# A change to a kernel

A Trainium2 kernel in raw Bass. Each change is traced through the code before it is run; then its result is given, and at the end why.

## The inputs

From the reference program:

~~~python
D_MODEL = 1024
BATCH = 1
SEQ = 256
DEPTH = 2
N_MIXERS = 2
N_ATTN_LAYERS = (DEPTH + 1) // 2
N_HGRN_LAYERS = DEPTH // 2
ATT_HEADS = 16
ATT_HEAD_DIM = 64
ATT_KV_HEADS = 2
Q_LORA_RANK = 256
IDX_HEADS = 8
IDX_DIM = 128
INDEX_TOPK = 256
Q_BLOCK = 128
ATT_KV_DIM = ATT_KV_HEADS * ATT_HEAD_DIM
ATT_IN_DIM = Q_LORA_RANK + 2 * ATT_KV_DIM + IDX_DIM + IDX_HEADS
HGRN_EXPAND = 128
HGRN_HEADS = D_MODEL // HGRN_EXPAND
HGRN_F_DIM = HGRN_HEADS * HGRN_EXPAND
HGRN_V_DIM = D_MODEL // HGRN_HEADS
HGRN_CHUNK = 64
HGRN_IN_DIM = 2 * HGRN_F_DIM + D_MODEL + D_MODEL
D_FF = -(-8 * D_MODEL // (3 * 256)) * 256
ROPE_THETA = 500000.0
ATT_ROT_DIM = ATT_HEAD_DIM // 4
IDX_ROT_DIM = IDX_DIM // 4
DEEPNORM_ALPHA = (2 * DEPTH) ** 0.25
DEEPNORM_BETA = (8 * DEPTH) ** -0.25
LN_EPS = 1e-5
RMS_EPS = 1e-6
DEPTH_2 = 1
CHUNK = 64
GLA_HEADS = 4
GLA_DK = 128
GLA_DV = 256
GLA_LOWRANK = 16
GLA_GATE_TEMP = 16.0
MLA_HEADS = 8
MLA_Q_LORA = 384
MLA_KV_LORA = 256
MLA_NOPE = 128
def setup_inputs(seed=0):
    out = dict(first_inputs(seed))
    for name, value in second_inputs(seed + 1).items():
        if name != "x":
            out[name + "_2"] = value
    return out
def setup_inputs(seed=0):
    import zlib
    import numpy as np
    out = dict(_drawn_inputs(seed))
    spreads = {}
    factors = {'att_g_cq': 7.5,
     'att_g_ik': 7.673,
     'att_b_ik': 8.0,
     'hgrn_g_norm': 7.647,
     'gla_norm_2': 27.536,
     'q_norm_2': 8.0,
     'kv_norm_2': 8.0,
     'b_gate_2': 8.0,
     'post_mix_norm_2': 3.307,
     'pre_ffn_norm_2': 3.423,
     'post_ffn_norm_2': 17.106,
     'b_a2_2': 3.976}
    for name, (base, spread) in spreads.items():
        noise = np.random.default_rng([zlib.crc32(name.encode()), seed]).standard_normal(out[name].shape)
        drawn = base * np.exp(spread * noise) if base else spread * noise
        out[name] = __import__('jax').numpy.asarray(drawn.astype(out[name].dtype))
    for name, factor in factors.items():
        out[name] = (out[name] * factor).astype(out[name].dtype)
    return out
~~~

## The kernel

This version passes the check below. Parts that the changes do not touch are left out, as marked.

~~~python
import math
import numpy as np
import concourse.bass as bass
from concourse import mybir
from contextlib import ExitStack
F32 = mybir.dt.float32
F32R = mybir.dt.float32r
BF16 = mybir.dt.bfloat16
I32 = mybir.dt.int32
ALU = mybir.AluOpType
ACT = mybir.ActivationFunctionType
AX = mybir.AxisListType
T = 256
D = 1024
P = 128
KD = D // P
# ... lines 17 to 20 left out
HEADS, HD, KVH = 16, 64, 2
IH, ID = 8, 128
TOPK = min(256, T // 4)
ROT, IROT = HD // 4 // 2, ID // 4 // 2
# ... lines 25 to 36 left out
IW = ID + IH
RING = 6
TW = 2048
class Signal:
    def __init__(self, sem):
        self.sem, self.n, self.read = sem, 0, {}
    def up(self, k=1):
        self.n += k
        return k
    def now(self):
        return self.n
    def due(self, engine, k=1):
        self.read[id(engine)] = self.read.get(id(engine), 0) + k
        return self.read[id(engine)]
# ... lines 51 to 54 left out
def weight_tiles(A):
    tiles, marks = [], {}
    def mark(name):
        marks[name] = len(tiles)
    def rows(w, a, b):
        return w[a * P:b * P].reshape(b - a, P, -1).transpose(1, 0, 2).reshape(P, -1)
    def columns(w, a, n):
        tiles.append(w.reshape(KD, P, -1)[:, :, a:a + n].transpose(1, 0, 2).reshape(P, -1))
# ... lines 63 to 66 left out
    def row_blocks(name, w):
        mark(name)
        for j in range(w.shape[0] // (2 * P)):
            tiles.append(rows(w, 2 * j, 2 * j + 2))
    def ffn(name, gate, up, down):
        mark(name)
        both = np.stack([gate.reshape(KD, P, NF // 2, 256), up.reshape(KD, P, NF // 2, 256)], axis=3)
        for p in range(NF // 2):
            for h in range(2):
                tiles.append(both[4 * h:4 * h + 4, :, p].transpose(1, 0, 2, 3).reshape(P, -1))
# ... lines 77 to 80 left out
    tiles.append(np.concatenate([keys, np.zeros((P, TW - KD * IW), keys.dtype)], axis=1))
    tiles.append(rows(A["att_w_iq"][0], 0, 2))
    columns(w_att, 256, 256)
    tiles.append(rows(A["att_w_uq"][0], 0, 2))
# ... lines 85 to 109 left out
    def padded(x):
        return np.concatenate([x, np.zeros((P, TW - x.shape[1]), x.dtype)], axis=1)
    tiles.append(padded(np.concatenate(
        [uq[k, :, :, MN + x * HR:MN + (x + 1) * HR].reshape(P, -1) for k in range(KQ) for x in range(2)], axis=1)))
    for j in range(2):
        tiles.append(padded(np.concatenate([uq[k, :, 4 * j:4 * j + 4, 0:MN].reshape(P, -1) for k in range(KQ)], axis=1)))
    mark("ukv")
    for j in range(2):
        tiles.append(A["w_ukv_2"][0].reshape(2, P, -1)[:, :, j * 1024:(j + 1) * 1024].transpose(1, 0, 2).reshape(P, -1))
# ... lines 119 to 122 left out
    return np.stack(tiles), marks
# ... lines 124 to 132 left out
def build(nc, A, out, marks):
    ctx = ExitStack()
    with ctx:
        def sb(name, shape, dt=F32):
            return ctx.enter_context(nc.sbuf_tensor(name, shape, dt))
        def sem(name):
            return ctx.enter_context(nc.semaphore(name))
        wh = sb("wh", [P, RING, TW], F32R)
        with nc.sbuf_tensor("stage", [P, RING, TW], F32) as stage:
            pass
        wl = sb("wl", [P, RING, TW], F32R)
        x_res = sb("x_res", [P, 2, D])
        xh = sb("xh", [P, KD, T], F32R)
# ... lines 146 to 156 left out
        trig = sb("trig", [P, 2, 2, 24])
# ... lines 158 to 162 left out
        with nc.sbuf_tensor("arena", [P, ARENA], F32) as arena:
# ... lines 164 to 190 left out
        x_raw = cut(0, KD, T)
# ... lines 192 to 197 left out
        kit, kis = cut(16288, T), cut(16544, 2, P)
        tmp = cut(16800, 4, 256)
# ... lines 200 to 225 left out
        lat, kx = cut(14752, 5, T), cut(17312, 2, 2, P)
        tmp2 = cut(13728, 4, T)
        rp = cut(14752, 4, 2 * T)
# ... lines 229 to 235 stand in the diff
        def signals(names):
            return [Signal(sem(n)) for n in names.split()]
        consts, reduced, xt_ps, xt_done, xh_done, x_ready, nh_done, nx_ready = signals(
            "consts reduced xt_ps xt_done xh_done x_ready nh_done nx_ready")
        gains_in = sem("gains_in")
        y0_ps, var_ready, rs_ready, xn_ready, x2_ready, h2_ready = signals(
            "y0_ps var_ready rs_ready xn_ready x2_ready h2_ready")
# ... lines 243 to 249 stand in the diff
        ki_var, ki_rstd, cq_ready, kd_ready, kt_ps, kt_ready = signals(
            "ki_var ki_rstd cq_ready kd_ready kt_ps kt_ready")
        iq_rot, iqt_ps, iqt_done, ix_ps, relu_done, q_copied, taken, best = signals(
# ... lines 253 to 265 left out
        FIRST = dict(marks)
# ... lines 267 to 269 left out
        tiles = range(FIRST["end"])
        KQ = QL2 // P
        HR = MR // 2
        come = [16 * (n // RING + 1) for n in tiles]
        def load(sp, n):
            if n >= RING:
                sp.wait_ge(used, n - RING + 1)
            if n == 1:
                sp.dma_start(stage[:, 1, 0:KD * IW], A["tiles"][1, :, 0:KD * IW]).then_inc(stage_in[1], 16)
                return
            sp.dma_start(stage[:, ring(n), :], A["tiles"][n]).then_inc(stage_in[ring(n)], 16)
        def ring(n):
            return n % RING
        def hi(act, n):
            act.wait_ge(stage_in[ring(n)], come[n])
            part = slice(0, KD * IW if n == 1 else TW)
            nc.scalar.activation(wh[:, ring(n), part], stage[:, ring(n), part], ACT.Copy).then_inc(hi_done, 1)
        def lo(pool, n):
            pool.wait_ge(hi_done, n + 1)
            nc.gpsimd.tensor_tensor(wl[:, ring(n), :], stage[:, ring(n), :], wh[:, ring(n), :].bitcast(F32),
                                    ALU.subtract).then_inc(lo_done, 1)
        his = [1]
        def hi_until(act, n):
            while his[0] <= min(n, len(tiles) - 1):
                hi(act, his[0])
                his[0] += 1
        V = nc.vector
        mm = nc.tensor.matmul
        def mm3(out_, lhs, rhs, start, stop, skip=False):
            (lh, ll), (rh, rl) = lhs, rhs
            mm(out_, lh, rh, start=start, stop=False, skip_group_check=skip)
            mm(out_, lh, rl, start=False, stop=False, skip_group_check=skip)
# ... lines 302 to 308 stand in the diff
            low_ready(pe, n)
            s = ring(n)
            for m, c in enumerate(m_cols):
                for k in range(kt):
# ... lines 313 to 315 left out
                    last = mm3(ps[:, b + m // 2, m % 2 * T:(m % 2 + 1) * T],
                               (wh[:, s, o:o + P], wl[:, s, o:o + P]), (xh[:, x0 + k, :], xl[:, x0 + k, :]),
# ... lines 318 to 321 left out
        def tile_b(pe, n, outs, kt=KD, width=256, cols=256, done=True, fresh=None):
            low_ready(pe, n)
            s = ring(n)
            for t, c, out_ in outs:
                x = slice(t * P, (t + 1) * P)
                for k in range(kt):
# ... lines 328 to 330 left out
                    last = mm3(out_, (xh[:, k, x], xl[:, k, x]),
                               (wh[:, s, o:o + cols], wl[:, s, o:o + cols]), k == 0, k == kt - 1)
# ... lines 333 to 335 left out
        def rows_t(pe, n, t, bank, k_hi, k_lo, start, stop, src=None, halves=(0, 1)):
            low_ready(pe, n)
            s, x = ring(n), slice(t * P, (t + 1) * P)
            high, low = src or (xh, xl)
            for c in halves:
                for k in range(2):
                    o = k * D + c * 512
                    last = mm3(ps[:, bank + c, :], (high[:, k_hi + k, x], low[:, k_lo + k, x]),
                               (wh[:, s, o:o + 512], wl[:, s, o:o + 512]), start and k == 0, stop and k == 1, skip=True)
# ... lines 345 to 374 left out
        def setup_act2(act):
            act.wait_ge(reduced.sem, reduced.due(act))
            nc.scalar.activation(trig[:, :, :, :].rearrange("p c t f -> p (c t f)"),
# ... lines 378 to 385 left out
        def step(dve, ins):
            ins.then_inc(dve_step.sem, dve_step.up())
            dve.wait_ge(dve_step.sem, dve_step.now())
        def reduce_angles(dve, x, n, y, width):
            for c in range(2):
                cols = slice(c * width, (c + 1) * width)
# ... lines 392 to 394 left out
            for part in TURN:
                step(dve, V.scalar_tensor_tensor(out=y if part is TURN[-1] else x, in0=n, scalar=-part, in1=x,
                                                 op0=ALU.mult, op1=ALU.add))
            step(dve, V.tensor_scalar(y[:, 0:width], y[:, 0:width], math.pi / 2, None, ALU.add))
            return V.tensor_scalar(x, y, 3.1415925, -3.1415925, ALU.min, ALU.max)
        def first_low(n, c):
# ... lines 401 to 414 stand in the diff
            dve.wait_ge(c_in, 16)
            f24 = tmp[:, 0, 0:2]
            step(dve, V.tensor_copy(f24, pos_i))
# ... lines 418 to 473 left out
        def two(x, c):
            return x[:, 2 * c:2 * c + 2, :]
        def bank2(b):
            return ps[:, b, :].rearrange("p (k t) -> p k t", k=2)
        def bank4(b):
# ... lines 479 to 497 stand in the diff
            ).then_inc(x_ready.sem, x_ready.up())
        def rope(engine, step, done, scratch, x, cs, heads, half):
            cos, sin = (cs[c].unsqueeze(1).to_broadcast([P, heads, half]) for c in range(2))
            lo_, up = x[:, :, 0:half], x[:, :, half:2 * half]
            m = [scratch[:, j, 0:heads * half].rearrange("p (h f) -> p h f", h=heads) for j in range(4)]
            engine.tensor_tensor(m[0], lo_, cos, ALU.mult)
            engine.tensor_tensor(m[1], up, sin, ALU.mult)
            engine.tensor_tensor(m[2], up, cos, ALU.mult)
            engine.tensor_tensor(m[3], lo_, sin, ALU.mult).then_inc(step.sem, step.up())
# ... lines 507 to 510 left out
        def rope_ps(dve, done, x, cos, sin, half, to, m_ps, m_sb, scale=None):
            lo_, up = x[..., 0:half], x[..., half:2 * half]
            def times(out_, y, c):
                if scale is None:
                    return V.tensor_tensor(out_, y, c, ALU.mult)
                return V.scalar_tensor_tensor(out=out_, in0=y, scalar=scale, in1=c, op0=ALU.mult, op1=ALU.mult)
            times(m_ps[0], lo_, cos)
            times(m_sb[0], up, sin)
            times(m_ps[1], up, cos)
            step(dve, times(m_sb[1], lo_, sin))
            V.tensor_tensor(to[..., 0:half], m_ps[0], m_sb[0], ALU.subtract)
            V.tensor_tensor(to[..., half:2 * half], m_ps[1], m_sb[1], ALU.add).then_inc(done.sem, done.up())
        def cs_q(t):
            return trig[:, 0, t, 0:ROT], trig[:, 1, t, 0:ROT]
        def cs_i(t):
            return trig[:, 0, t, ROT:24], trig[:, 1, t, ROT:24]
        def heads_of(b, f):
            return ps[:, b:b + 2, :].rearrange("p b (h f) -> p (b h) f", f=f)
        def keep_warm(bank, count):
            for _ in range(count):
                mm(ps[:, bank, 0:P], ident[:], ident[:], start=True, stop=True)
        CQ_BANK = (0, 3)
# ... lines 533 to 544 stand in the diff
            last.then_inc(used, 1)
            low_ready(pe, 1)
            for t in range(2):
                x = slice(t * P, (t + 1) * P)
                for k in range(KD):
                    o = k * IW
                    last = mm3(ps[:, 1, t * T:t * T + IW], (xh[:, k, x], xl[:, k, x]),
                               (wh[:, 1, o:o + IW], wl[:, 1, o:o + IW]), k == 0, k == KD - 1)
            last.then_inc(used, 1)
            def query(n, t, bank):
                low_ready(pe, n)
                s, x = ring(n), slice(t * P, (t + 1) * P)
                for c in range(2):
                    for k in range(2):
                        o = k * D + c * 512
                        last = mm3(ps[:, bank[c], :], (hh[:, 20 + k, x], hl[:, k, x]),
                                   (wh[:, s, o:o + 512], wl[:, s, o:o + 512]), k == 0, k == 1)
                return last
            def index_turn(t):
                pe.wait_ge(iq_done.sem, iq_done.due(pe))
                for h in range(IH):
                    last = nc.tensor.transpose(ps[:, 4 + 2 * t + h // 4, h % 4 * P:(h % 4 + 1) * P],
                                               iq[:, t, h * P:(h + 1) * P], ident[:])
                    if h % 4 == 3:
                        last.then_inc(iqt_ps.sem, iqt_ps.up())
            def keys_part(t, ks):
                x = slice(t * P, (t + 1) * P)
                for k in ks:
                    o = k * 256
                    last = mm3(ps[:, 2, t * T:(t + 1) * T], (xh[:, k, x], xl[:, k, x]),
                               (wh[:, 3, o:o + T], wl[:, 3, o:o + T]), k == 0, k == KD - 1)
                return last
            def weigh(t, bank, width):
                pe.wait_ge(dw_ready.sem, dw_ready.due(pe))
                for h in range(IH):
                    if h % (2 if t else 4) == 0:
                        pe.wait_ge(relu_done.sem, relu_done.due(pe))
# ... lines 582 to 602 stand in the diff
                if h % 4 == 0:
                    pe.wait_ge(iqt_done.sem, iqt_done.due(pe))
                last = mm(ps[:, late[h // 2], h % 2 * T:(h % 2 + 1) * T], iqt[:, h, P:T], kit, start=True, stop=True)
                if h % 2:
                    last.then_inc(ix_ps.sem, ix_ps.up())
            index_turn(0)
            weigh(1, 0, T)
            pe.wait_ge(iqt_done.sem, iqt_done.due(pe, 2))
            for h in range(IH):
# ... lines 612 to 619 stand in the diff
            query(4, 1, (6, 7)).then_inc(used, 1)
            pe.wait_ge(kd_ready.sem, kd_ready.due(pe, 2 * KVH))
            for gr in range(KVH):
# ... lines 623 to 656 left out
            pe.wait_ge(x_ready.sem, x_ready.due(pe, 2))
# ... lines 658 to 664 left out
        def attend_pe(pe, pairs, logits, weighted, warm=0):
            def value(i):
                pe.wait_ge(pts_done.sem, pts_done.due(pe))
                if i >= 2:
                    pe.wait_ge(x_ready.sem, x_ready.due(pe))
# ... lines 670 to 674 left out
            keep_warm(7, warm)
# ... lines 676 to 691 left out
        def attend_act(act, pairs, scale, outputs):
            def exps(i):
                act.wait_ge(nmx_ready.sem, nmx_ready.due(act))
                for e in range(2):
                    for t, (c0, c1) in enumerate(((0, P), (P, 3 * P))):
                        at = 8 + 8 * (i % 2) + 2 * e + t
                        x = lg[i % 3][:, e, c0:c1]
                        ins = nc.scalar.activation(x, x, ACT.Exp, bias=small[:, at + 4:at + 5], scale=scale,
                                                   accum_out=small[:, 16 + at:17 + at])
                ins.then_inc(p_ready.sem, p_ready.up())
            exps(0)
            exps(1)
            for i in range(pairs):
                act.wait_ge(pt_ps.sem, pt_ps.due(act))
                nc.scalar.activation(pts[:, i % 2, :, :], ps[:, 4:6, 0:3 * P], ACT.Copy
# ... lines 707 to 714 left out
        def attend_dve(dve, pairs, scale, bias, outputs):
# ... lines 716 to 732 left out
            def normalised(i):
# ... lines 734 to 737 left out
                for e in range(2):
                    for t, (c0, c1) in enumerate(((0, P), (P, 3 * P))):
                        x = lg[i % 3][:, e, c0:c1]
                        w = at + 4 + 2 * e + t
                        ins = V.tensor_scalar(x, x, small[:, w:w + 1], None, ALU.mult)
                ins.then_inc(pn_ready.sem, pn_ready.up())
# ... lines 744 to 757 left out
        def dsa_act(act):
# ... lines 759 to 761 left out
            for k in range(2):
                last = nc.scalar.activation(hh[:, 20 + k, :], ps[:, CQ_BANK[k], 0:T], ACT.Copy, scale=gt[:, 44 + k:45 + k])
            last.then_inc(cqh_done.sem, cqh_done.up())
            hi_until(act, 3)
# ... lines 766 to 772 left out
            act.wait_ge(ki_var.sem, ki_var.due(act))
            nc.scalar.activation(small[:, 66:70:2], small[:, 61:65:2], ACT.Ln, bias=eps[:, 0:1]
            ).then_inc(act_step.sem, act_step.up())
# ... lines 776 to 789 stand in the diff
                                     heads_of(4 + 2 * t, P)[:, :, 2 * IROT:], ACT.Copy, scale=small[:, 4 + t:5 + t]
                ).then_inc(iq_done.sem, iq_done.up())
            def index_turned(t):
                for b in range(2):
                    act.wait_ge(iqt_ps.sem, iqt_ps.due(act))
                    nc.scalar.activation(iqt[:, 4 * b:4 * b + 4, t * P:(t + 1) * P], bank4(4 + 2 * t + b), ACT.Copy
# ... lines 796 to 812 stand in the diff
            for t in range(2):
                for gr in range(KVH):
                    nc.scalar.activation(kd[:, t, gr, :, :],
                                         kr[:, t, gr * HD:(gr + 1) * HD].unsqueeze(1).to_broadcast([P, 2, HD]), ACT.Copy
                    ).then_inc(kd_ready.sem, kd_ready.up())
            act.wait_ge(q_ps.sem, q_ps.due(act))
            for c in range(2):
# ... lines 820 to 826 stand in the diff
            last.then_inc(kpad_done.sem, kpad_done.up())
            act.wait_ge(q1_rot.sem, q1_rot.due(act))
            nc.scalar.activation(q[:, 1, :].rearrange("p (h f) -> p h f", h=HEADS)[:, :, 2 * ROT:],
                                 heads_of(6, HD)[:, :, 2 * ROT:], ACT.Copy, scale=small[:, 5:6]
            ).then_inc(q1_done.sem, q1_done.up())
            for c in range(4):
                act.wait_ge(qt_ps.sem, qt_ps.due(act))
                nc.scalar.activation(two(qt, c), bank2(Q_BANK[c]), ACT.Copy).then_inc(qt_done.sem, qt_done.up())
            hi_until(act, 10)
            def outputs(i):
                nc.scalar.activation(xh[:, i, :], ps[:, 6 + i % 2, 0:T], ACT.Copy
                ).then_inc(oh_done.sem, oh_done.up())
            attend_act(act, HEADS // 2, HD ** -0.5, outputs)
        def dsa_dve(dve):
# ... lines 841 to 845 left out
            ki = bank2(1)[:, :, 0:ID]
            dve.wait_ge(used, 2)
            for t in range(2):
                last = V.bn_stats(small[:, 40 + 6 * t:46 + 6 * t], ki[:, t, :])
# ... lines 850 to 855 left out
            for t in range(2):
                last = V.tensor_scalar(ki[:, t, :], ki[:, t, :], small[:, 60 + 2 * t:61 + 2 * t],
                                       small[:, 70 + 2 * t:71 + 2 * t], ALU.subtract, ALU.mult)
            step(dve, last)
# ... lines 860 to 871 stand in the diff
                m1 = [tmp[:, j, 0:P].rearrange("p (h f) -> p h f", h=IH) for j in range(2)]
                rope_ps(dve, iq_rot, heads_of(4 + 2 * t, P), c_, s_, IROT,
                        iq[:, t, :].rearrange("p (h f) -> p h f", h=IH), m0, m1, small[:, 4 + t:5 + t])
                dve.wait_ge(iq_rot.sem, iq_rot.now())
# ... lines 876 to 881 stand in the diff
            index_rope(0)
            for t in (1, 0):
                for h in range(IH):
# ... lines 885 to 923 left out
            c_, s_ = (x.unsqueeze(1).to_broadcast([P, HEADS, ROT]) for x in cs_q(1))
            m0 = [ps[:, 0, P * j:P * (j + 1)].rearrange("p (h f) -> p h f", h=HEADS) for j in range(2)]
            m1 = [tmp[:, j, 0:P].rearrange("p (h f) -> p h f", h=HEADS) for j in range(2)]
            rope_ps(dve, q1_rot, heads_of(6, HD), c_, s_, ROT,
                    q[:, 1, :].rearrange("p (h f) -> p h f", h=HEADS), m0, m1, small[:, 5:6])
            dve.wait_ge(q1_rot.sem, q1_rot.now())
            def outputs(i):
                V.tensor_tensor(xl[:, i, :], ps[:, 6 + i % 2, 0:T], xh[:, i, :].bitcast(F32), ALU.subtract
                ).then_inc(x_ready.sem, x_ready.up())
            attend_dve(dve, HEADS // 2, HD ** -0.5, sbias[:], outputs)
        def dsa_pool(pool):
            pool.wait_ge(kr_done.sem, kr_done.due(pool))
            cos, sin = (trig[:, c, :, 0:ROT].unsqueeze(2).to_broadcast([P, 2, KVH, ROT]) for c in range(2))
            x = kr[:, :, 0:P].rearrange("p t (h f) -> p t h f", h=KVH)
            lo_, up = x[..., 0:ROT], x[..., ROT:2 * ROT]
            m = [tmp[:, j, P:P + 32].rearrange("p (t h f) -> p t h f", t=2, h=KVH) for j in range(4)]
            gp = nc.gpsimd
            gp.tensor_tensor(m[0], lo_, cos, ALU.mult)
            gp.tensor_tensor(m[1], up, sin, ALU.mult)
            gp.tensor_tensor(m[2], up, cos, ALU.mult)
            gp.tensor_tensor(m[3], lo_, sin, ALU.mult).then_inc(pool_step.sem, pool_step.up())
# ... lines 945 to 950 left out
            rope(nc.gpsimd, pool_step, q_rot, tmp[:, :, P:], q[:, 0, :].rearrange("p (h f) -> p h f", h=HEADS),
                 cs_q(0), HEADS, ROT)
# ... lines 953 to 965 left out
        def flip_act(act, t, bank):
            for b in range(2):
                act.wait_ge(xt_ps.sem, xt_ps.due(act))
                nc.scalar.activation(xh[:, 4 * b:4 * b + 4, t * P:(t + 1) * P], bank4(bank + b), ACT.Copy
                ).then_inc(xh_done.sem, xh_done.up())
        def flip_dve(dve, t, bank):
            for b in range(2):
                dve.wait_ge(xh_done.sem, xh_done.due(dve))
                to, of = (w[:, 4 * b:4 * b + 4, t * P:(t + 1) * P] for w in (xl, xh))
                V.tensor_tensor(to, bank4(bank + b), of.bitcast(F32), ALU.subtract
                ).then_inc(x_ready.sem, x_ready.up())
# ... lines 977 to 995 left out
        def layer_norm_dve(dve, t, bank, g, b_, gains, done):
# ... lines 997 to 1008 left out
            for b in range(2):
                c = slice(b * 512, (b + 1) * 512)
# ... lines 1011 to 1027 left out
        def pre_act(act, t, bank):
# ... lines 1029 to 1038 left out
            for b in range(2):
                nc.scalar.activation(ps[:, bank + b, :], x_res[:, t, b * 512:(b + 1) * 512], ACT.Copy,
                                     scale=stat[:, 36 + t:37 + t]).then_inc(h2_ready.sem, h2_ready.up())
        def pre_dve(dve, t, bank, g):
            for b in range(2):
                c = slice(b * 512, (b + 1) * 512)
# ... lines 1045 to 1055 left out
        def ffn_pe(pe, base, G, TP, flip, src=None, after=None):
            mul, ready = h_mul.seen(pe), h_ready.seen(pe)
            def product(n, t, part=range(4)):
                p, h = (n - base) // 2, (n - base) % 2
                low_ready(pe, n)
                s, x = ring(n), slice(t * P, (t + 1) * P)
                for k in part:
                    o = k * 512
                    last = mm3(ps[:, pair_bank(G, p, t), :], (xh[:, 4 * h + k, x], xl[:, 4 * h + k, x]),
                               (wh[:, s, o:o + 512], wl[:, s, o:o + 512]), h + k == 0, h == 1 and k == 3, skip=True)
# ... lines 1066 to 1075 left out
            for i in range(4):
                if i < 2:
                    pe.wait_ge(x_ready.sem, x_ready.due(pe))
# ... lines 1079 to 1088 left out
            for i in range(4):
                if i < 2:
                    pe.wait_ge(x_ready.sem, x_ready.due(pe))
# ... lines 1092 to 1129 left out
        def ffn_act(act, base, TP, G):
            nc.scalar.preload_act_table(ACT.Silu)
            mul = h_mul.seen(act)
            def round_up(p):
                act.wait_ge(tp_ps.sem, tp_ps.due(act))
                nc.scalar.activation(hh[:, 2 * p:2 * p + 2, :], bank2(TP + p % 2), ACT.Copy
                ).then_inc(hh_done.sem, hh_done.up())
            for p in range(PAIRS):
                n = base + 2 * p
                for t in range(2):
# ... lines 1140 to 1147 left out
                    hi_until(act, n + 5 + t)
# ... lines 1149 to 1172 left out
        def hgrn_pe(pe):
            for j in range(4):
                if j < 2:
                    pe.wait_ge(x_ready.sem, x_ready.due(pe))
# ... lines 1177 to 1180 left out
            for j in range(4):
                if j < 2:
                    pe.wait_ge(x_ready.sem, x_ready.due(pe))
# ... lines 1184 to 1197 left out
            def scores(h):
# ... lines 1199 to 1201 left out
                def chunks(column, k_, q_):
                    for c in range(NCH):
                        t = slice(c * CH, (c + 1) * CH)
# ... lines 1205 to 1271 left out
            pe.wait_ge(x_ready.sem, x_ready.due(pe, 2))
# ... lines 1273 to 1278 left out
            pe.wait_ge(x_ready.sem, x_ready.due(pe))
            out_rows(2, 0)
            turn(3)
            pe.wait_ge(x_ready.sem, x_ready.due(pe))
# ... lines 1283 to 1296 left out
        def hgrn_act(act):
# ... lines 1298 to 1300 left out
            def sigmoid(n, source, to, done):
                hi_until(act, n + 4)
# ... lines 1303 to 1312 left out
            def carries(j):
                for l in range(1, 8):
# ... lines 1315 to 1320 left out
                    nc.scalar.activation(carry(l, d), carry(l - 1, d), ACT.Copy).then_inc(carried.sem, carried.up())
# ... lines 1322 to 1325 left out
            def squares(h):
                act.wait_ge(av_ps.sem, h + 1)
                for t in range(2):
                    at = h % 4 * 2 + t
                    ins = nc.scalar.activation(o_sq[:, h % 2 * 2 + t, :], ps[:, 6, h % 2 * T + t * P:h % 2 * T + (t + 1) * P],
                                               ACT.Square, accum_out=small[:, at:at + 1])
                ins.then_inc(squared.sem, squared.up())
# ... lines 1333 to 1340 left out
            def uppers(j):
                act.wait_ge(xt_ps.sem, xt_ps.due(act))
                nc.scalar.activation(two(xh, j), bank2(j), ACT.Copy, scale=gt[:, 43:44]).then_inc(xh_done.sem, xh_done.up())
# ... lines 1344 to 1380 left out
        def hgrn_dve(dve):
# ... lines 1382 to 1431 left out
            def norm(j):
                dve.wait_ge(hg_rs.sem, j + 1)
                dve.wait_ge(x_done.sem, HX_X.index(("g", j)) + 1)
                for e in range(2):
                    for t in range(2):
                        x = hgate[:, j, t, e * P:(e + 1) * P]
                        at = 16 + j % 2 * 4 + 2 * e + t
                        ins = V.scalar_tensor_tensor(out=x, in0=ps[:, 6, e * T + t * P:e * T + (t + 1) * P],
                                                     scalar=small[:, at:at + 1], in1=x, op0=ALU.mult, op1=ALU.mult)
                ins.then_inc(normed.sem, normed.up())
            def lowers(j):
                dve.wait_ge(xh_done.sem, xh_done.due(dve))
                V.scalar_tensor_tensor(out=two(xl, j), in0=bank2(j), scalar=gt[:, 43:44], in1=two(xh, j).bitcast(F32),
                                       op0=ALU.mult, op1=ALU.subtract).then_inc(x_ready.sem, x_ready.up())
# ... lines 1446 to 1506 left out
        def gla_pe(pe, flip):
# ... lines 1508 to 1513 left out
            for k in range(KD):
                if k == 4:
                    flip(pe)
                w = [y[:, ring(t_rest + 3), k * 256:(k + 1) * 256] for y in (wh, wl)]
                mm3(ps[:, 3, 0:T], (xh[:, k, 0:P], xl[:, k, 0:P]), w, k == 0, k == KD - 1)
# ... lines 1519 to 1594 left out
        def gla_act(act):
            for o in range(GATES_AT):
                n = t_rest + o
                hi_until(act, n + 4)
                if o == 5:
                    act.wait_ge(z_ps.sem, z_ps.due(act))
                    for h in range(GH):
                        ins = nc.scalar.activation(z[:, h * T:(h + 1) * T],
                                                   ps[:, 5 + h // 2, h % 2 * T:(h % 2 + 1) * T],
                                                   ACT.Identity, bias=gt[:, 32 + h:33 + h])
                    ins.then_inc(z_done.sem, z_done.up())
# ... lines 1606 to 1610 left out
                if j < 2:
                    nc.scalar.activation(gq[:, 2 * j:2 * j + 2, :], b, ACT.Copy, scale=GK ** -0.5
                    ).then_inc(b2_a.sem, b2_a.up())
                elif j < 4:
                    nc.scalar.activation(gk[:, 2 * j - 4:2 * j - 2, :], b, ACT.Copy).then_inc(b2_a.sem, b2_a.up())
                else:
                    nc.scalar.activation(two(sg, j - 4), b, ACT.Silu).then_inc(b2_a.sem, b2_a.up())
# ... lines 1618 to 1628 left out
            def gate(j):
                hi_until(act, t_gate + j + 4)
                act.wait_ge(used, t_gate + j + 1)
                for k in range(2):
                    m = 2 * j + k
                    ins = nc.scalar.activation(gates[:, m, :], bank2(j % 3)[:, k, :], ACT.Exp, scale=-1.0,
                                               bias=gt[:, m:m + 1])
                ins.then_inc(b2_a.sem, b2_a.up())
# ... lines 1637 to 1653 left out
            def uppers(h):
                act.wait_ge(xt_done.sem, xt_done.due(act))
                nc.scalar.activation(two(xh, h), two(sg, h), ACT.Copy).then_inc(nh_done.sem, nh_done.up())
# ... lines 1657 to 1668 left out
            hi_until(act, t_gwo + 4)
            sigmoid(2)
            sigmoid(3)
        def gla_dve(dve):
# ... lines 1673 to 1727 left out
            for h in range(GH):
# ... lines 1729 to 1735 left out
                for j in range(2):
                    ins = V.scalar_tensor_tensor(out=sg[:, 2 * h + j, :], in0=y[:, j, :], scalar=gt[:, 36 + j:37 + j],
                                                 in1=sg[:, 2 * h + j, :], op0=ALU.mult, op1=ALU.mult)
                ins.then_inc(xt_done.sem, xt_done.up())
                dve.wait_ge(xt_done.sem, xt_done.now())
            for t in range(2):
                for x in range(2):
                    c = GLR + QL2 + KVL2 + x * HR
                    ins = V.tensor_copy(kx[:, t, x, :].rearrange("p (a b) -> p a b", a=4),
                                        tk[:, t, c:c + HR].unsqueeze(1).to_broadcast([P, 4, HR]))
            ins.then_inc(kx_done.sem, kx_done.up())
            def gated(c):
                dve.wait_ge(used, t_gwo + c + 1)
                V.tensor_tensor(two(ya, c), bank2(4 + c), two(gates, c), ALU.mult).then_inc(ya_done.sem, ya_done.up())
# ... lines 1750 to 1753 left out
            for m in range(5):
                ins = V.tensor_scalar(lat[:, m, :], ps[:, m // 2, m % 2 * T:(m % 2 + 1) * T], gt[:, 38 + m:39 + m],
                                      None, ALU.mult)
            ins.then_inc(xt_done.sem, xt_done.up())
            gated(2)
            gated(3)
        def mla_pe(pe):
            pe.wait_ge(x_ready.sem, x_ready.due(pe))
# ... lines 1762 to 1767 left out
            for j, (kb, vb) in enumerate(((2, 4), (6, 0))):
# ... lines 1769 to 1774 left out
                for t in range(2):
                    for k in range(2):
                        x = slice(t * P, (t + 1) * P)
                        w = [y[:, s, k * 1024:(k + 1) * 1024].rearrange("p (h c) -> p h c", h=4)[:, :, MN:MN + MV]
                             for y in (wh, wl)]
                        last = mm3(ps[:, vb + t, :].rearrange("p (h c) -> p h c", h=4),
                                   (xh[:, 3 + k, x], xl[:, 3 + k, x]), w, k == 0, k == 1)
# ... lines 1782 to 1784 left out
            def logits(i):
                for e in range(2):
                    h = 2 * i + e
                    b = 2 * (i % 2) + e
                    for t, (c0, c1) in enumerate(((0, P), (P, 3 * P))):
                        y = slice(t * P, (t + 1) * P)
# ... lines 1791 to 1803 left out
            pe.wait_ge(x_ready.sem, x_ready.due(pe, 2))
            for j in range(4):
                tile_a(pe, t_mwo + j, 4 + j)
            for j in range(4):
                pe.wait_ge(x_ready.sem, x_ready.due(pe))
# ... lines 1809 to 1816 left out
        def mla_act(act):
            for i, (c0, c1) in enumerate(((GLR, GLR + QL2), (GLR + QL2, GLR + QL2 + KVL2))):
# ... lines 1819 to 1829 left out
                for t in range(2):
                    ins = nc.scalar.activation(tk[:, t, c0:c1], tk[:, t, c0:c1], ACT.Copy,
                                               scale=small[:, 4 + 2 * i + t:5 + 2 * i + t])
                    if (i, t) != (1, 1):
                        ins.then_inc(act_step.sem, act_step.up())
            ins.then_inc(lat_scaled.sem, lat_scaled.up())
            hi_until(act, t_gwo + 7)
            act.wait_ge(used, t_gwo + 4)
            act.wait_ge(xt_done.sem, xt_done.due(act))
            nc.scalar.activation(xh[:, 0:5, :], lat, ACT.Copy).then_inc(xh_done.sem, xh_done.up())
            for j, (to, n, b) in enumerate(((qn[:, 0:4, :], t_uq + 1, 6), (qn[:, 4:8, :], t_uq + 2, 0),
                                            (kn[:, 0:4, :], t_ukv, 2), (kn[:, 4:8, :], t_ukv + 1, 6))):
                hi_until(act, n + 3)
                act.wait_ge(used, n + 1)
                nc.scalar.activation(to, ps[:, b:b + 2, :].rearrange("p b (k t) -> p (b k) t", t=T), ACT.Copy
                ).then_inc(m_a.sem, m_a.up())
            hi_until(act, t_mwo + 3)
            def outputs(i):
                nc.scalar.activation(two(xh, i), bank2(6 + i % 2), ACT.Copy).then_inc(oh_done.sem, oh_done.up())
# ... lines 1849 to 1851 left out
            hi_until(act, t_out + 1)
            for c in range(4):
                act.wait_ge(xt_done.sem, xt_done.due(act))
                nc.scalar.activation(two(hh, c), bank2(4 + c), ACT.Copy).then_inc(xh_done.sem, xh_done.up())
                if c:
                    hi_until(act, t_out + min(1 + c, 3))
        def mla_dve(dve):
            dve.wait_ge(xh_done.sem, xh_done.due(dve))
            V.tensor_tensor(xl[:, 0:5, :], lat, xh[:, 0:5, :].bitcast(F32), ALU.subtract
            ).then_inc(x_ready.sem, x_ready.up())
            dve.wait_ge(trig_t_done.sem, trig_t_done.due(dve))
            cos, sin = trig_t[:, 0, :], trig_t[:, 1, :]
            k1, k2 = ps[:, 3, 0:T], ps[:, 3, T:2 * T]
            for j, (x, y) in enumerate(((k1, cos), (k2, sin), (k2, cos), (k1, sin))):
# ... lines 1866 to 1882 left out
            for x, (y, w, op) in enumerate(((q1, q2, ALU.subtract), (q2, q1, ALU.add))):
                V.tensor_tensor(rv[0], y, spread(cos), ALU.mult).then_inc(dve_step.sem, dve_step.up())
                dve.wait_ge(dve_step.sem, dve_step.now())
                V.tensor_tensor(rv[1], w, spread(sin), ALU.mult).then_inc(dve_step.sem, dve_step.up())
# ... lines 1887 to 1890 left out
            for j, vb in enumerate((4, 0)):
                dve.wait_ge(used, t_ukv + j + 1)
                for t in range(2):
                    ins = V.tensor_copy(vm[:, t, j * 512:(j + 1) * 512], ps[:, vb + t, :])
                    if t == 0:
                        ins.then_inc(dve_step.sem, dve_step.up())
                ins.then_inc(m_d.sem, m_d.up())
            V.tensor_copy(small[:, 80:82], small[:, 60:62]).then_inc(m_d.sem, m_d.up())
            def outputs(i):
                V.tensor_tensor(two(xl, i), bank2(6 + i % 2), two(xh, i).bitcast(F32), ALU.subtract
                ).then_inc(x_ready.sem, x_ready.up())
            attend_dve(dve, MH // 2, (MN + MR) ** -0.5, mbias[:], outputs)
            dve.wait_ge(gates_done.sem, 4)
            for c in range(5):
                if c < 4:
                    dve.wait_ge(used, t_mwo + c + 1)
                    V.tensor_tensor(bank2(4 + c), bank2(4 + c), two(gates, 4 + c), ALU.mult
                    ).then_inc(dve_step.sem, dve_step.up())
                    dve.wait_ge(dve_step.sem, dve_step.now())
                    V.tensor_tensor(bank2(4 + c), bank2(4 + c), two(ya, c), ALU.add
                    ).then_inc(xt_done.sem, xt_done.up())
                if c:
                    dve.wait_ge(xh_done.sem, xh_done.due(dve))
                    V.tensor_tensor(hl[:, 12 + 2 * c:14 + 2 * c, :], bank2(3 + c), two(hh, c - 1).bitcast(F32),
                                    ALU.subtract).then_inc(x_ready.sem, x_ready.up())
# ... lines 1916 to 1923 left out
        def finish_dve(dve):
            for t in range(2):
                arrived(dve, t, len(tiles))
                rms_add_dve(dve, t, 6 - 2 * t, 2, 12, x2_ready)
        def finish_sp(sp):
            for t in range(2):
                for c in range(2):
                    x = slice(c * 512, (c + 1) * 512)
                    sp.wait_ge(x2_ready.sem, 9 + 2 * t + c)
                    sp.dma_start(out[0, t * P:(t + 1) * P, x], x_res[:, t, x]).then_inc(stored, 16)
            sp.wait_ge(stored, 64)
# ... lines 1935 to 1945 stand in the diff
                load(sp, n)
            finish_sp(sp)
        @block.scalar
        def _(act):
            setup_x_act(act)
            hi_until(act, 2)
# ... lines 1952 to 1973 left out
            ffn_act(act, t_ffn2, 0, 4)
            hi_until(act, len(tiles))
            finish_act(act)
        @block.gpsimd
        def _(pool):
            setup_pool(pool)
            for n in range(2, 8):
                lo(pool, n)
            dsa_pool(pool)
            def until(n, m):
                for i in range(n, m):
                    lo(pool, i)
            lo(pool, 8)
            pool.wait_ge(pn_ready.sem, HEADS // 2)
            until(9, t_ffn0 + 12)
# ... lines 1989 to 1991 left out
            for c in range(4):
                pool.wait_ge(nh_done.sem, nh_done.due(pool))
                nc.gpsimd.tensor_tensor(two(xl, c), two(sg, c), two(xh, c).bitcast(F32), ALU.subtract
                ).then_inc(nx_ready.sem, nx_ready.up())
            until(t_gwo + 3, len(tiles))
# ... lines 1997 to 2023 left out
def kernel(**inputs):
# ... lines 2025 to 2029 left out
    arrays["inv24"] = np.concatenate([frequencies(500000.0, ROT), frequencies(500000.0, IROT)])[None, :]
# ... lines 2031 to 2034 left out
    arrays["x_t"] = np.asarray(arrays["x"])[0].T.reshape(KD, P, T).transpose(1, 0, 2)
    arrays["tiles"], marks = weight_tiles({k: np.asarray(arrays.pop(k)) for k in TILED})
# ... lines 2037 to 2045 left out
~~~

## The check

Each version is built for the chip and then run in the instruction-level simulator with its race detector on. The run must end, and the outputs must be finite and agree with the reference within bounds. A version can fail by a data race, a semaphore race, a deadlock, NaN or inf, wrong values, a read of memory that it has not written, or a refusal by the build. The simulator fills memory that was never written with NaN and refuses most reads of bytes that still belong to an earlier tile.

## Change 1, to the kernel above

~~~diff
--- before.py
+++ after.py
@@ -229,7 +229,7 @@
         ps = ctx.enter_context(nc.psum_tensor("ps", [P, 8, 512], F32))
         x_in, pos_in, c_in, stored = sem("x_in"), sem("pos_in"), sem("c_in"), sem("stored")
         late_in = sem("late_in")
-        xt_in, xt2_in, first_in = sem("xt_in"), sem("xt2_in"), sem("first_in")
+        xt_in = sem("xt_in")
         stage_in = [sem(f"stage_in{s}") for s in range(RING)]
         hi_done, lo_done, used = sem("hi_done"), sem("lo_done"), sem("used")
         act_step, dve_step, pool_step = Signal(sem("act_step")), Signal(sem("dve_step")), Signal(sem("pool_step"))
@@ -243,7 +243,7 @@
         gu_ps, tp_ps, hh_done, v0_ps = signals("gu_ps tp_ps hh_done v0_ps")
         numbers, trig_done, reduced_t, trig_t_done = signals("numbers trig_done reduced_t trig_t_done")
         first_hi, first_lo = signals("first_hi first_lo")
-        HALF = TW // 2
+        QUARTER = TW // 4
         cqh_done, sq_done, ss_ps, rs_cq, iq_ps, iq_done, q_ps, q1_rot, q1_done, kr_done, kis_ready, k_rot = signals(
             "cqh_done sq_done ss_ps rs_cq iq_ps iq_done q_ps q1_rot q1_done kr_done kis_ready k_rot")
         kd_ps, kpad_done, score_ps, scored, dw_ready = signals("kd_ps kpad_done score_ps scored dw_ready")
@@ -302,7 +302,7 @@
             return mm(out_, ll, rh, start=False, stop=stop, skip_group_check=skip)
         def low_ready(pe, n):
             if n == 1:
-                pe.wait_ge(first_lo.sem, 3)
+                pe.wait_ge(first_lo.sem, 5)
             else:
                 pe.wait_ge(lo_done, n - 1)
         def tile_a(pe, n, b, kt=KD, width=256, m_cols=(0, 128), x0=0, done=True, fresh=None):
@@ -401,14 +401,14 @@
             V.tensor_tensor(wl[:, n, c], stage[:, n, c], wh[:, n, c].bitcast(F32), ALU.subtract
             ).then_inc(first_lo.sem, first_lo.up())
         def setup_dve(dve):
-            x_lo(dve, 0, x_raw)
-            x_lo(dve, 1, x_raw)
-            dve.wait_ge(first_hi.sem, 1)
-            first_low(0, slice(0, HALF))
-            x_lo(dve, 2, x_raw)
-            x_lo(dve, 3, x_raw)
-            dve.wait_ge(hi_done, 1)
-            first_low(0, slice(HALF, TW))
+            for c in range(4):
+                x_lo(dve, c, x_raw)
+            for c in range(4):
+                if c < 3:
+                    dve.wait_ge(first_hi.sem, c + 1)
+                else:
+                    dve.wait_ge(hi_done, 1)
+                first_low(0, slice(c * QUARTER, (c + 1) * QUARTER))
             dve.wait_ge(hi_done, 2)
             first_low(1, slice(0, KD * IW))
             dve.wait_ge(pos_in, 16)
@@ -479,19 +479,18 @@
             return ps[:, b, :].rearrange("p (k n) -> p k n", k=4)
         def setup_x_act(act):
             nc.scalar.preload_act_table_set("natural_log_exp_and_others")
+            act.wait_ge(xt_in, 16)
+            for c in range(4):
+                nc.scalar.activation(two(xh, c), two(x_raw, c), ACT.Copy).then_inc(xh_done.sem, xh_done.up())
+            act.wait_ge(stage_in[0], 16)
+            for c in range(4):
+                part = slice(c * QUARTER, (c + 1) * QUARTER)
+                ins = nc.scalar.activation(wh[:, 0, part], stage[:, 0, part], ACT.Copy)
+                if c < 3:
+                    ins.then_inc(first_hi.sem, first_hi.up())
+                else:
+                    ins.then_inc(hi_done, 1)
             setup_loads(act)
-            def x_hi(c):
-                nc.scalar.activation(two(xh, c), two(x_raw, c), ACT.Copy).then_inc(xh_done.sem, xh_done.up())
-            act.wait_ge(xt_in, 16)
-            x_hi(0)
-            x_hi(1)
-            act.wait_ge(first_in, 16)
-            nc.scalar.activation(wh[:, 0, 0:HALF], stage[:, 0, 0:HALF], ACT.Copy).then_inc(first_hi.sem, first_hi.up())
-            act.wait_ge(xt2_in, 16)
-            x_hi(2)
-            x_hi(3)
-            act.wait_ge(stage_in[0], 16)
-            nc.scalar.activation(wh[:, 0, HALF:TW], stage[:, 0, HALF:TW], ACT.Copy).then_inc(hi_done, 1)
         def x_lo(dve, c, src):
             dve.wait_ge(xh_done.sem, xh_done.due(dve))
             V.tensor_tensor(two(xl, c), two(src, c), two(xh, c).bitcast(F32), ALU.subtract
@@ -533,12 +532,12 @@
         Q_BANK = (1, 3, 4, 5)
         def dsa_pe(pe):
             pe.wait_ge(consts.sem, consts.due(pe, 2))
-            keep_warm(7, 9)
-            for half in range(2):
-                pe.wait_ge(first_lo.sem, half + 1)
-                pe.wait_ge(x_ready.sem, x_ready.due(pe, 2))
+            keep_warm(7, 12)
+            for c in range(4):
+                pe.wait_ge(first_lo.sem, c + 1)
+                pe.wait_ge(x_ready.sem, x_ready.due(pe))
                 for m in range(2):
-                    for k in range(4 * half, 4 * half + 4):
+                    for k in range(2 * c, 2 * c + 2):
                         o = k * 256 + m * P
                         last = mm3(ps[:, CQ_BANK[m], 0:T], (wh[:, 0, o:o + P], wl[:, 0, o:o + P]),
                                    (xh[:, k, :], xl[:, k, :]), k == 0, k == KD - 1)
@@ -582,21 +581,19 @@
                     last = mm(ps[:, bank, 0:width], dw[:, t * IH + h, :], relus[t][:, h, :], start=h == 0, stop=h == IH - 1)
                 last.then_inc(score_ps.sem, score_ps.up())
             pe.wait_ge(cq_ready.sem, cq_ready.due(pe))
-            query(2, 1, (6, 7)).then_inc(iq_ps.sem, iq_ps.up())
             pe.wait_ge(sq_done.sem, sq_done.due(pe))
             for t in range(2):
                 for k in range(2):
                     last = mm(ps[:, 3, t:t + 1], cqt[:, k, t * P:(t + 1) * P], mean_hd[:, 0:1], start=k == 0, stop=k == 1)
             last.then_inc(ss_ps.sem, ss_ps.up())
+            query(2, 1, (6, 7)).then_inc(iq_ps.sem, iq_ps.up())
             query(2, 0, (4, 5)).then_inc(used, 1)
+            index_turn(1)
             pe.wait_ge(rs_cq.sem, 1)
             pe.wait_ge(kis_ready.sem, kis_ready.due(pe))
             for t in range(2):
                 last = nc.tensor.transpose(ps[:, 3, P + t * P:2 * P + t * P], kis[:, t, :], ident[:])
             last.then_inc(kt_ps.sem, kt_ps.up())
-            low_ready(pe, 3)
-            keys_part(0, range(0, 4))
-            index_turn(1)
             pe.wait_ge(kt_ready.sem, kt_ready.due(pe))
             late = (1, 3, 6, 7)
             for h in range(IH):
@@ -612,8 +609,10 @@
                 last = mm(ps[:, 4 + h // 4, h % 4 * P:(h % 4 + 1) * P], iqt[:, h, 0:P], kit[:, 0:P], start=True, stop=True)
                 if h % 4 == 3:
                     last.then_inc(ix_ps.sem, ix_ps.up())
+            low_ready(pe, 3)
+            keys_part(0, range(0, 4))
+            weigh(0, 1, P)
             keys_part(0, range(4, KD))
-            weigh(0, 1, P)
             keys_part(1, range(KD)).then_inc(used, 1)
             pe.wait_ge(scored.sem, 2)
             query(4, 0, (1, 3)).then_inc(q_ps.sem, q_ps.up())
@@ -776,14 +775,13 @@
             act.wait_ge(act_step.sem, act_step.now())
             nc.scalar.activation(small[:, 70:74:2], small[:, 66:70:2], ACT.Exp, scale=-0.5
             ).then_inc(ki_rstd.sem, ki_rstd.up())
-            hi_until(act, 4)
             act.wait_ge(ss_ps.sem, ss_ps.due(act))
             nc.scalar.activation(small[:, 2:4], ps[:, 3, 0:2], ACT.Ln, scale=0.5, bias=eps[:, 1:2]
             ).then_inc(act_step.sem, act_step.up())
             act.wait_ge(act_step.sem, act_step.now())
             nc.scalar.activation(small[:, 4:6], small[:, 2:4], ACT.Exp, scale=-0.5).then_inc(rs_cq.sem, rs_cq.up())
             act.wait_ge(rs_cq.sem, rs_cq.now())
-            hi_until(act, 5)
+            hi_until(act, 4)
             def index_plain(t):
                 act.wait_ge(iq_rot.sem, iq_rot.due(act))
                 nc.scalar.activation(iq[:, t, :].rearrange("p (h f) -> p h f", h=IH)[:, :, 2 * IROT:],
@@ -796,17 +794,18 @@
                     ).then_inc(iqt_done.sem, iqt_done.up())
             index_plain(1)
             index_turned(1)
-            index_plain(0)
             for c, b in enumerate((1, 3, 6, 7)):
                 act.wait_ge(ix_ps.sem, ix_ps.due(act))
                 nc.scalar.activation(two(relus[1], c), bank2(b), ACT.Relu).then_inc(relu_done.sem, relu_done.up())
+                if c == 0:
+                    index_plain(0)
             index_turned(0)
-            hi_until(act, 6)
+            hi_until(act, 5)
             for b in range(2):
                 act.wait_ge(ix_ps.sem, ix_ps.due(act))
                 nc.scalar.activation(relus[0][:, 4 * b:4 * b + 4, :], bank4(4 + b), ACT.Relu
                 ).then_inc(relu_done.sem, relu_done.up())
-            hi_until(act, 7)
+            hi_until(act, 6)
             act.wait_ge(used, 4)
             nc.scalar.activation(kr, bank2(2), ACT.Copy).then_inc(kr_done.sem, kr_done.up())
             act.wait_ge(k_rot.sem, k_rot.due(act))
@@ -820,7 +819,7 @@
                 last = nc.scalar.activation(q[:, 0, c * 512:(c + 1) * 512], ps[:, 1 + 2 * c, :], ACT.Copy,
                                             scale=small[:, 4:5])
             last.then_inc(q_copied.sem, q_copied.up())
-            hi_until(act, 8)
+            hi_until(act, 7)
             act.wait_ge(kd_ps.sem, kd_ps.due(act))
             for e in range(2):
                 last = nc.scalar.activation(kpad[e * HD:(e + 1) * HD, :, e, :], bank2(2)[e * HD:(e + 1) * HD, :, :], ACT.Copy)
@@ -860,12 +859,13 @@
             step(dve, V.tensor_tensor(ki, ki, kg[:, 0:1, :].to_broadcast([P, 2, P]), ALU.mult))
             step(dve, V.tensor_tensor(ki, ki, kg[:, 1:2, :].to_broadcast([P, 2, P]), ALU.add))
             dve.wait_ge(trig_done.sem, trig_done.due(dve))
-            cos, sin = (trig[:, c, :, ROT:24] for c in range(2))
-            m_ps = [ps[:, 2, 64 * j:64 * j + 32].rearrange("p (t f) -> p t f", t=2) for j in range(2)]
-            m_sb = [tmp[:, j, 0:32].rearrange("p (t f) -> p t f", t=2) for j in range(2)]
-            rope_ps(dve, dve_step, ki, cos, sin, IROT, kis, m_ps, m_sb)
-            V.tensor_copy(kis[:, :, 2 * IROT:], ki[:, :, 2 * IROT:]).then_inc(kis_ready.sem, kis_ready.up())
-            dve.wait_ge(kis_ready.sem, kis_ready.now())
+            def keys_rope():
+                cos, sin = (trig[:, c, :, ROT:24] for c in range(2))
+                m_ps = [ps[:, 2, 64 * j:64 * j + 32].rearrange("p (t f) -> p t f", t=2) for j in range(2)]
+                m_sb = [tmp[:, j, 0:32].rearrange("p (t f) -> p t f", t=2) for j in range(2)]
+                rope_ps(dve, dve_step, ki, cos, sin, IROT, kis, m_ps, m_sb)
+                V.tensor_copy(kis[:, :, 2 * IROT:], ki[:, :, 2 * IROT:]).then_inc(kis_ready.sem, kis_ready.up())
+                dve.wait_ge(kis_ready.sem, kis_ready.now())
             def index_rope(t):
                 c_, s_ = (x.unsqueeze(1).to_broadcast([P, IH, IROT]) for x in cs_i(t))
                 m0 = [ps[:, 0, P * j:P * (j + 1)].rearrange("p (h f) -> p h f", h=IH) for j in range(2)]
@@ -876,6 +876,7 @@
             dve.wait_ge(iq_ps.sem, iq_ps.due(dve))
             dve.wait_ge(rs_cq.sem, rs_cq.due(dve))
             index_rope(1)
+            keys_rope()
             dve.wait_ge(kt_ps.sem, kt_ps.due(dve))
             V.tensor_copy(kit, ps[:, 3, P:3 * P]).then_inc(kt_ready.sem, kt_ready.up())
             dve.wait_ge(used, 3)
@@ -1935,11 +1936,8 @@
         block = ctx.enter_context(nc.Block())
         @block.sync
         def _(sp):
-            sp.dma_start(x_raw[:, 0:4, :], A["x_t"][:, 0:4, :]).then_inc(xt_in, 16)
-            sp.dma_start(stage[:, 0, 0:HALF], A["tiles"][0, :, 0:HALF]).then_inc(first_in, 16)
-            sp.dma_start(x_raw[:, 4:8, :], A["x_t"][:, 4:8, :]).then_inc(xt2_in, 16)
-            sp.dma_start(stage[:, 0, HALF:TW], A["tiles"][0, :, HALF:TW]).then_inc(stage_in[0], 16)
-            for n in range(1, RING):
+            sp.dma_start(x_raw, A["x_t"]).then_inc(xt_in, 16)
+            for n in range(RING):
                 load(sp, n)
             sp.dma_start(x_res[:], A["x"][0].rearrange("(t p) d -> p t d", p=P)).then_inc(x_in, 16)
             for n in range(RING, len(tiles)):
~~~

### Trace

1. Hunks in order.
- Semaphores `xt2_in`, `first_in` go.
- `HALF` becomes `QUARTER = 512`.
- `low_ready` for tile 1 waits `first_lo` 5.
- `setup_dve`: four `x_lo`, then four quarter `first_low` on slot 0.
- `setup_x_act`: four xh copies, four wh quarters, `setup_loads` last.
- `dsa_pe` start: 12 warm matmuls, four rounds of two k.
- PE middle: ss matmuls ahead of `query(2, 1)`; `index_turn(1)` ahead of the kis transposes; `keys_part(0, range(0, 4))` moved down past the index products.
- PE later: `weigh(0, 1, P)` between the halves of `keys_part(0)`.
- ACT: `hi_until` targets 4,5,6,7,8 become none,4,5,6,7; `index_plain(0)` moves inside the relu loop.
- DVE: `keys_rope()` runs after `index_rope(1)`.
- SP: x_t in one DMA, tile 0 through `load`.

2. Input loads. `load(sp, 0)` sends all of tile 0 with +16 on `stage_in[0]`; ACT waits `stage_in[0]` 16, equal to `come[0] = 16*(0+1)`. `xt_in` 16 covers all eight k blocks of x_raw. No printed line keeps the removed names. Could PE starve while `setup_loads` runs last? PE waits `consts`, whose producers are in left-out lines, but ACT's earlier waits are only on SP DMAs, which wait for nothing when n < 6. No cycle is visible there.

3. Tile 0 quarters. ACT: c=0,1,2 raise `first_hi` to 1,2,3; c=3 raises `hi_done` to 1. DVE waits `first_hi` 1,2,3, then `hi_done` 1, and writes wl columns 0:512, 512:1024, 1024:1536, 1536:2048. The stage tensor is released before `wl` is allocated, apparently at the same bytes, so each subtract would be in place. It runs only on a quarter that ACT has finished reading. PE round c reads o = k*256 + m*128 for k = 2c, 2c+1, thus columns 512c to 512c+511, after `first_lo` c+1 and x_ready c+1. Last round: k=6,7, stop at k=7. `first_low(1)` brings `first_lo` to 5, matching `low_ready`. The counts agree.

4. Bank 3 and the ss matmuls. Do they overwrite cq too early? Both waits, `cq_ready` and `sq_done`, still stand before them; `query(2, 1)` uses banks 6,7 only. ACT reads 3[0:2] after `ss_ps`, and the transposes into 3[128:384] wait `rs_cq` 1, incremented after that Ln has been waited for. Ordered.

5. `index_turn(1)` writes banks 6,7. DVE's `index_rope(1)` reads them, then `index_plain(1)` on ACT waits `iq_rot` and raises `iq_done`; PE waits that. The transposes therefore follow both readers. Does this order close a cycle? DVE: `iq_ps`, `rs_cq`, `index_rope(1)`, `keys_rope`, wait `kt_ps`. ACT: `rs_cq`, `hi_until(act, 4)`, `index_plain(1)`. PE: query(2,1), query(2,0), `index_turn(1)`, wait `kis_ready`. Each need has an earlier producer: no cycle.

6. `keys_rope` scratch: bank 2 and `tmp[:, j, 0:32]`. The rope in `index_rope(1)` ends with the wait on `iq_rot.now()`, so tmp reuse is ordered on DVE. PE's first bank 2 write, `keys_part`, is now after `kt_ready`, itself after `kis_ready`. ki in bank 1 is read before `kis_ready`; PE's late products into bank 1 follow `kt_ready`. Ordered.

7. Late products at h=0..7 go to banks 1,3,6,7. h=0 waits `iqt_done` 1, h=4 waits 2, so banks 6,7 have been read. ACT's loop after c=0 waits `iq_rot` for t=0; DVE gets there via `kt_ps`, the kit copy and `used` 3, which query(2,0) gave. PE's `index_turn(0)` then waits `iq_done`. No cycle. `weigh(0, 1, P)` writes bank 1 only after relu_done; the open group in `keys_part(0)` lies in bank 2, and the Trainium skill confines a first-matmul clear to its own bank, so the split group keeps its sum.

8. Now the `hi_until` targets. Pool's stream is unchanged: `for n in range(2, 8): lo(pool, n)` and then `dsa_pool(pool)`. `lo(pool, 7)` holds `pool.wait_ge(hi_done, 8)`. `hi(act, n)` takes `hi_done` to n+1: tile 0 gives 1, tile 1 gives 2, and tile 7 gives 8. So Pool cannot start `dsa_pool` until ACT has issued and finished hi(7).

9. ACT's stream after the change: `hi_until(act, 4)` after rs_cq, `hi_until(act, 5)` after `index_turned(0)`, `hi_until(act, 6)` after the relus, giving `hi_done` 7. Then `act.wait_ge(used, 4)`, kr copy with `kr_done`, and `act.wait_ge(k_rot.sem, k_rot.due(act))`. Only after the kd copies, the `q_ps` wait and the q copies comes `hi_until(act, 7)`. Before the change the call ahead of `used` 4 was `hi_until(act, 7)`, giving `hi_done` 8.

10. Who raises `k_rot`? The key rotation is in `dsa_pool`: it waits `kr_done`, takes `x = kr[...]`, computes four products with gpsimd and signals `pool_step`. The finishing lines are left out, but no other printed stream rotates kr, and the q rope that follows there uses `q_rot`. So `k_rot` comes from Pool after those products. Could an earlier left-out ACT line reach tile 7? The explicit targets 4, 5 and 6 follow the left-out lines, and an earlier jump past them would make those calls empty.

11. The cycle: ACT waits `k_rot`; Pool raises it after lo(7); lo(7) waits `hi_done` 8; hi(7) stands behind the ACT wait. Pool stops with `hi_done` at 7. The Trainium skill describes each engine's own instruction stream, and ScalarE's queue as strict FIFO, so hi(7) cannot overtake. PE then waits `kd_ready` for ever, too.

12. Weighing. Steps 2 to 7 show ordered accesses and matching counts. The wait cycle of step 11 does not depend on timing: every schedule meets it in the first attention layer. The forecast is a hang, with the ACT queue stopped at `k_rot` and the Pool queue at `hi_done` 8. The residual doubt is the unseen `k_rot` increment.

Verdict before the run: it deadlocks (chance of passing: 4 in 100).

### Result

The version deadlocked.

~~~text
DeadlockException: Deadlock detected!
simulate(): machine quiescent with 71 timeline(s) still parked — deadlock:
  core 0 I-1710: parked on SemWait { wait: SyncWait { sync_type: semaphore, id: 112, ant_name: Some("hi_done"), wait_mode: sem_ge_imm, wait_value: Some(8), wait_reg: None }, receive_overhead_ns: 35 }
  core 0 I-2258: parked on SemWait { wait: SyncWait { sync_type: semaphore, id: 178, ant_name: Some("lg_ps"), wait_mode: sem_ge_imm, wait_value: Some(1), wait_reg: None }, receive_overhead_ns: 7 }
[cut]
~~~

## Trying a fix

Step 11 found this fault. The message's `hi_done` 8 is Pool's wait in `lo(pool, 7)`; `lg_ps` 1 is likely its downstream victim. The message is cut before the ACT wait. A repair must supply hi(7) before ACT waits `k_rot`; raising that one target leaves Pool's order intact.

~~~diff
--- before.py
+++ after.py
@@ -806,5 +806,5 @@
                 nc.scalar.activation(relus[0][:, 4 * b:4 * b + 4, :], bank4(4 + b), ACT.Relu
                 ).then_inc(relu_done.sem, relu_done.up())
-            hi_until(act, 6)
+            hi_until(act, 7)
             act.wait_ge(used, 4)
             nc.scalar.activation(kr, bank2(2), ACT.Copy).then_inc(kr_done.sem, kr_done.up())
~~~

Tile 7 goes to slot 1, and its load waits only for `used` 2, which PE gives early. So hi(7) stands ahead of ACT's wait for `k_rot`: it can finish, `hi_done` reaches 8 and Pool enters `dsa_pool`. The later `hi_until(act, 7)` becomes empty; tile 8 then comes with `hi_until(act, 10)`, and Pool needs it only after `dsa_pool`. The remaining risk is a race or second wait cycle in the reordered PE and DVE streams, hidden so far by the hang. Chance of passing: 87 in 100.

The patched version passed the check.

The run confirms that this target breaks the cycle: the program ends with right values, and no race or second wait cycle shows. It was not run on a chip. The patch cures the fault. It gives up putting off tile 7 past the `k_rot` wait and leaves the later `hi_until(act, 7)` empty; the change's other shifted targets stay. The sentence before the run that a repair must supply hi(7) before ACT waits `k_rot` is too strong: the other place to mend is Pool's `range(2, 8)`, with tile 7 taken after `dsa_pool`.

## Why change 1 failed

Two in-order queues must not each wait on an increment that the other gives only later. The rule comes from the code and the message; the Trainium skill's PSUM page calls the ScalarE and GpSimdE queues strict FIFO. Before the change, ACT converted every tile that Pool takes ahead of the key rotation before it waited for that rotation. The same waits would hang a chip (not run).

The trace in hindsight. The message reports the Pool half of the cycle, the wait for `hi_done` 8; the ACT half comes from the code and is borne out by the repair. Steps 8 to 11 decided it. Step 10 rested on left-out lines for the increment of `k_rot`; the result, and a repair that only moves hi(7) ahead of that wait, agree with its reading. Step 2's `consts` producers also stand in lines not printed, and step 3's "apparently at the same bytes" rests on where the allocator puts `wl` after `stage` is released; the pass of the patched version shows no fault there in the simulator. The trace named no second fault.

To carry over. When a conversion on one queue is put off past a wait, list the other queues that consume it and check that none must have that tile before giving the signal waited for.
